# A change to a kernel

A Trainium2 kernel in Tile. Each change is traced through the code before it is run; then its result is given, and at the end why.

## The inputs

From the reference program:

~~~python
D_MODEL = 1024
BATCH = 1
SEQ = 512
DEPTH = 2
GRID_W = 64
CTX_LEN = 256
HEAD_DIM = 64
A_HEADS = (D_MODEL // HEAD_DIM) // 2
A_KV_HEADS = 2
A_WIDTH = A_HEADS * HEAD_DIM
B_HEADS = (D_MODEL // HEAD_DIM) // 2
B_WIDTH = B_HEADS * HEAD_DIM
DECAY_LORA = 64
ICLR_LORA = 64
GATE_LORA = 128
C_HEADS = D_MODEL // HEAD_DIM
C_KV_HEADS = 4
C_WIDTH = C_HEADS * HEAD_DIM
WINDOW = 128
Q_BLOCK = 128
D_FF = 2816
N_MOD = 9
ROPE_THETA = 10000.0
EPS = 1e-6
GN_EPS = 64e-5
NEG_BIG = -1e30
A_COLS = A_WIDTH + 2 * A_KV_HEADS * HEAD_DIM
A_SPLITS = (A_WIDTH, A_WIDTH + A_KV_HEADS * HEAD_DIM)
RWKV_COLS = 3 * B_WIDTH + 2 * DECAY_LORA + 2 * ICLR_LORA + GATE_LORA
RWKV_SPLITS = (B_WIDTH, 2 * B_WIDTH, 3 * B_WIDTH, 3 * B_WIDTH + 2 * DECAY_LORA,
               3 * B_WIDTH + 2 * DECAY_LORA + 2 * ICLR_LORA)
EVEN_COLS = A_COLS + RWKV_COLS
ODD_COLS = C_WIDTH + 2 * C_KV_HEADS * HEAD_DIM
ODD_SPLITS = (C_WIDTH, C_WIDTH + C_KV_HEADS * HEAD_DIM)
def setup_inputs(seed: int = 0) -> dict:
    key = jax.random.key(seed)
    ks = iter(jax.random.split(key, 32))
    nrm = lambda shape, s: s * jax.random.normal(next(ks), shape, jnp.float32)
    uni = lambda shape, lo, hi: jax.random.uniform(next(ks), shape, jnp.float32, lo, hi)
    n_even = (DEPTH + 1) // 2
    n_odd = DEPTH // 2
    D = D_MODEL
    return {
        "x": nrm((BATCH, SEQ, D), 1.0),
        "c": nrm((BATCH, D), 1.0),
        "ctx": nrm((BATCH, CTX_LEN, D), 1.0),
        "c_ctx": nrm((D,), 1.0),
        "w_mod": nrm((DEPTH, D, N_MOD * D), 0.5 * D ** -0.5),
        "b_mod": nrm((DEPTH, N_MOD * D), 0.02),
        "ffn_in": nrm((DEPTH, 2, D, 2 * D_FF), D ** -0.5),
        "ffn_out": nrm((DEPTH, 2, D_FF, D), D_FF ** -0.5),
        "even_w_in": nrm((n_even, D, EVEN_COLS), D ** -0.5),
        "even_w_out": nrm((n_even, A_WIDTH + B_WIDTH, D), (A_WIDTH + B_WIDTH) ** -0.5),
        "q_gain": 1.0 + nrm((n_even, HEAD_DIM), 0.05),
        "k_gain": 1.0 + nrm((n_even, HEAD_DIM), 0.05),
        "rwkv_mu": uni((n_even, 2, RWKV_COLS), 0.0, 0.5),
        "rwkv_w0": uni((n_even, 2, B_WIDTH), -4.0, 1.0),
        "rwkv_w2": nrm((n_even, 2, DECAY_LORA, B_WIDTH), 0.1),
        "rwkv_a0": nrm((n_even, 2, B_WIDTH), 0.5),
        "rwkv_a2": nrm((n_even, 2, ICLR_LORA, B_WIDTH), 0.1),
        "rwkv_g2": nrm((n_even, GATE_LORA, B_WIDTH), GATE_LORA ** -0.5),
        "rwkv_k_k": 0.85 + nrm((n_even, B_WIDTH), 0.05),
        "rwkv_k_a": 1.0 + nrm((n_even, B_WIDTH), 0.05),
        "rwkv_r_k": nrm((n_even, B_HEADS, HEAD_DIM), 0.1),
        "rwkv_gn_w": 1.0 + nrm((n_even, B_WIDTH), 0.05),
        "rwkv_gn_b": nrm((n_even, B_WIDTH), 0.02),
        "odd_w_in": nrm((n_odd, D, ODD_COLS), D ** -0.5),
        "odd_w_out": nrm((n_odd, C_WIDTH, D), C_WIDTH ** -0.5),
        "sink": nrm((n_odd, C_HEADS), 1.0),
        "final_gain": 1.0 + nrm((D,), 0.05),
    }
def setup_inputs(seed=0):
    import zlib
    import numpy as np
    out = dict(_drawn_inputs(seed))
    spreads = {}
    factors = {'q_gain': 8.0,
     'k_gain': 8.0,
     'rwkv_w2': 4.328,
     'rwkv_k_k': 6.825,
     'rwkv_k_a': 5.184,
     'rwkv_gn_w': 8.0,
     'rwkv_gn_b': 32.859,
     'sink': 8.0}
    for name, (base, spread) in spreads.items():
        noise = np.random.default_rng([zlib.crc32(name.encode()), seed]).standard_normal(out[name].shape)
        drawn = base * np.exp(spread * noise) if base else spread * noise
        out[name] = __import__('jax').numpy.asarray(drawn.astype(out[name].dtype))
    for name, factor in factors.items():
        out[name] = (out[name] * factor).astype(out[name].dtype)
    return out
~~~

## The kernel

This version passes the check below. Parts that the changes do not touch are left out, as marked.

~~~python
import itertools
import math
from contextlib import ExitStack, nullcontext
from types import SimpleNamespace
import numpy as np
import concourse.bass as bass
import concourse.tile as tile
from concourse import mybir
F32 = mybir.dt.float32
F32R = mybir.dt.float32r
I32 = mybir.dt.int32
AF = mybir.ActivationFunctionType
# ... lines 13 to 16 left out
P = 128
D = 1024
KD = 8
NL = 512
NC = 256
# ... lines 22 to 25 left out
NEG = -1e30
# ... lines 27 to 43 left out
        self.name, self.T = name, T
        self.done = set()
        self.h, self.g = "h" + name, "pL" if name == "L" else "gC"
    def use(self, wp, tp, banks, acc=None, lock=False):
        self.wp, self.tp, self.banks, self.acc, self.lock = wp, tp, itertools.cycle(banks), acc, lock
class Kernel:
    def __init__(self, tc, aps, stop=None):
        self.tc, self.nc, self.aps, self.stop = tc, tc.nc, aps, stop
        self.L, self.C = Stream("L", NL), Stream("C", NC)
        self.tasks, self.spare, self.parts, self.queue = [], [], None, []
        self.open = self.pause = False
        self.free, self.jobs, self.early, self.due = [], [], [], None
# ... lines 56 to 58 left out
    def t(self, pool, shape, tag, dtype=F32, **kw):
        return pool.tile(shape, dtype, tag=tag, name=tag, **kw)
    def small(self, tag, bufs, pool=None):
        return self.t(pool or self.tp, [P, 256], tag, bufs=bufs)
    def bank(self, tag="d"):
        n = 512 * self.sbanks if tag == "s" else 512
        return self.ps.tile([P, n], F32, tag=tag, name=tag, bufs=self.banks[tag])[:, :512]
# ... lines 66 to 72 left out
    def pair(self, s, tag, dtype=F32R):
        if tag == "hC":
            if not self.spare:
                x = self.t(self.ap, [P, 2, 2, s.T], tag, dtype)
                self.spare = [(x[:, i, 0], x[:, i, 1]) for i in (1, 0)]
            return self.spare.pop()
        x = self.t(self.ap, [P, 2, s.T], tag, dtype)
        return x[:, 0], x[:, 1]
    def split(self, src, hi, lo, eng=None):
        self.nc.scalar.activation(hi, src, AF.Copy)
        (eng or self.nc.vector).tensor_tensor(lo, src, hi.bitcast(F32), op=ALU.subtract)
    def weights(self, src, n, s):
        nc, pool = self.nc, s.wp
        out = []
        for c in range(0, n, 512):
            w = min(512, n - c)
            if self.early:
                raw = self.early.pop(0)
            else:
                raw = self.t(pool, [P, 512], "raw", bufs=4 if pool is self.wp else 3)
                nc.sync.dma_start(raw[:, :w], src[:, c : c + w])
            hi = self.t(pool, [P, 512], "whi", F32R, bufs=3)
            lo = self.t(pool, [P, 512], "wlo", F32R, bufs=3)
            self.split(raw[:, :w], hi[:, :w], lo[:, :w])
            out += [(hi[:, i : i + P], lo[:, i : i + P]) for i in range(0, w, P)]
        return out
    def mm3(self, out, w, mh, ml, first, last):
        mm = self.nc.tensor.matmul
        mm(out, w[0], mh, start=first, stop=False)
        mm(out, w[0], ml, start=False, stop=False)
        mm(out, w[1], mh, start=False, stop=last)
    def go(self, gen):
        try:
            while True:
                next(gen)
        except StopIteration as e:
            return e.value
    def spawn(self, gen):
        self.parts.append([0.5, self.clock, gen])
    def later(self, gen):
        if self.parts is None:
            self.go(gen)
        else:
            self.queue.append(gen)
# ... lines 117 to 123 left out
    def rest(self):
        if self.pause:
            yield "rest"
    def merge(self, *gens, keep=None):
        gens += (keep,) if keep else ()
        self.parts, self.clock = [[rank, 0.0, gen] for rank, gen in enumerate(gens)], 0.0
        owed = 0.0
        with self.tc.manual_schedule(engines={mybir.EngineType.PE}):
            while self.parts:
                self.pause = keep is not None and len(self.parts) == 1
                ready = [p for p in self.parts if p[1] <= self.clock]
                if not ready:
                    self.clock = min(p[1] for p in self.parts)
                    continue
                p = min(ready, key=lambda p: p[0])
                if keep is not None and owed > 0:
                    p = next((q for q in ready if q[2] is keep), p)
                try:
                    with self.tc.high_priority(self.urgent[p[2]]) if p[2] in self.urgent else nullcontext():
                        step = next(p[2])
                except StopIteration:
                    self.parts.remove(p)
                    continue
                if step == "rest":
                    if len(self.parts) == 1:
                        break
                elif step is None:
                    p[1] = self.clock + 0.2
                else:
                    self.clock += step[0]
                    owed = min(owed + self.share * step[0], 2) - (step[0] if p[2] is keep else 0)
                    p[1] = self.clock + step[1] * 1.32
        self.parts, self.pause = None, False
# ... lines 157 to 160 left out
    def background(self, n):
        self.credit = min(self.credit + n, 5)
        for _ in range(min(int(self.credit), len(self.tasks) + 1) if self.started else 0):
            self.credit -= 1
            rest, self.due = self.due, self.tasks.pop(0)() if self.tasks else None
            if rest:
                rest()
    def load(self, pool, name, shape):
        x = self.t(pool, shape, name)
        self.nc.scalar.dma_start(x, self.aps[name])
        return x
    def constants(self):
        nc, cp = self.nc, self.cp
        self.par = par = self.load(cp, "par", [P, NPAR + 1])
        self.ident = self.load(cp, "ident", [P, P])
# ... lines 176 to 178 left out
        for i, v in enumerate((EPS, GN_EPS, -0.5)):
            nc.vector.memset(self.cols[:, i : i + 1 if i < 2 else 6], v)
        self.eps, self.gneps, self.mhalf = self.cols[:, 0:1], self.cols[:, 1:2], self.cols[:, 2:6]
        self.bones = self.load(cp, "bones", [P, P])
        self.ident2 = self.t(cp, [P, 64], "ident2")
        for q in (slice(0, 64), slice(64, 128)):
# ... lines 185 to 190 left out
        nc.vector.tensor_tensor(self.mu, par[:, C_MU0 : C_MU0 + 15], par[:, C_MU1 : C_MU1 + 15], op=ALU.add)
        ts(self.mu, self.mu, -1.0, 1.0, op0=ALU.mult, op1=ALU.add)
        self.half = self.t(cp, [P, 16], "half")
        ts(self.half, par[:, C_W0 : C_W0 + 16], 0.5, None, op0=ALU.mult)
        self.ka1 = self.t(cp, [P, 4], "ka1")
        ts(self.ka1, par[:, C_KA : C_KA + 4], -1.0, 1.0, op0=ALU.mult, op1=ALU.add)
        self.mods = {(l, s): self.t(cp, [P, 9, KD], f"mod{l}{s.name}") for l in (0, 1) for s in (self.L, self.C)}
    def silu2(self, x, th):
        self.nc.scalar.activation(th, x, AF.Tanh, scale=0.5)
        self.nc.vector.scalar_tensor_tensor(x, th, 1.0, x, op0=ALU.add, op1=ALU.mult)
    def mod_load(self, l, n, tag):
# ... lines 202 to 235 stand in the diff
            if v and l == 1 and i >= 5:
                continue
            out = self.mods[l, s][:, i, ns]
            e = v and eng or nc.vector
            sl = slice(8 * i + ns.start, 8 * i + ns.stop)
            e.tensor_tensor(out, self.modacc[:, l, v, sl], self.bmod[:, l, sl], op=ALU.add)
            if i % 3 == 1:
                e.tensor_scalar(out, out, 1.0, None, op0=ALU.add)
            elif i in (2, 8):
# ... lines 245 to 252 stand in the diff
            out += [lambda i=i, n=n, m=m: task(i, n, m) for n in range(8 * i, 8 * i + 8, m)]
        return out
    def rstd(self, sums, n, scale, eps, thread="d"):
        r = self.t(self.tp, [P, 4], "r" + thread, bufs=2)[:, :n]
        self.nc.scalar.activation(r, sums, AF.Identity, scale=scale, bias=eps)
        self.nc.gpsimd.tensor_tensor(r, r, self.mhalf[:, :n], op=ALU.pow)
        return r
    def spread(self, out, r):
        m = out.shape[0]
        for a in range(out.shape[1] // P):
            self.nc.tensor.matmul(out[:, a * P : (a + 1) * P], r[a].to_broadcast([P, m]), self.ident, start=True, stop=True)
    def square(self, s, d, eng):
        if d == 0:
            s.sq = [s.acc()]
            x = s.sq[0]
        else:
            x = self.t(s.tp, [P, 512], "sq", bufs=2 if s.tp is self.tp else 1)[:, : s.T]
        self.nc.scalar.activation(x, s.X[d], AF.Square)
        if d == KD - 1:
            s.sq.append(x)
        elif d:
            eng.tensor_tensor(s.sq[0], s.sq[0], x, op=ALU.add)
    def rms(self, s):
        nc, nt = self.nc, s.T // P
        tag = None
        if s.lock:
            ps, tag = yield from self.scores()
            sums, out = ps[:, 512 : 512 + nt], ps[:, : s.T]
        else:
            sums = self.bank_of(s)[:, :nt]
            out = self.bank_of(s)[:, : s.T]
        for a in range(nt):
            for i, x in enumerate(s.sq):
                nc.tensor.matmul(sums[:, a : a + 1], x[:, a * P : (a + 1) * P], self.ones, start=i == 0, stop=i == 1)
        r = self.rstd(sums, nt, 1.0 / D, self.eps, s.name)
        yield 0.43 * nt, 1.5
        self.spread(out, [r[:, a : a + 1] for a in range(nt)])
        yield 0.22 * nt, 0.4
        return out, tag
    def head_rms(self, ps, sq, scale, eps, thread, wide=None):
        nc = self.nc
        for a in (0, 1):
            nc.tensor.matmul(ps[:, 256 + 2 * a : 258 + 2 * a], sq[:, a * P : (a + 1) * P], self.bones[:, 0:P:64], start=True, stop=True)
        r = self.rstd(ps[:, 256:260], 4, scale, eps, thread)
# ... lines 297 to 301 left out
        else:
            nc.scalar.activation(wide.rearrange("p (a c) -> p a c", c=64), r.unsqueeze(2).to_broadcast([P, 4, 64]), AF.Copy)
# ... lines 304 to 308 left out
    def modulate(self, s, l, i, k, r, out):
        nc, m = self.nc, self.mods[l, s]
        shift, scale = m[:, i, k : k + 1], m[:, i + 1, k : k + 1]
        if k % 2 == 0:
            s.x = self.pair(s, s.g, F32)
        x = s.x[k % 2]
        nc.vector.scalar_tensor_tensor(x, s.X[k], scale, r, op0=ALU.mult, op1=ALU.mult)
        nc.scalar.activation(out[0], x, AF.Identity, bias=shift)
        nc.vector.scalar_tensor_tensor(out[1], x, shift, out[0].bitcast(F32), op0=ALU.add, op1=ALU.subtract)
    def norm_mod(self, s, l, i):
        out = [self.pair(s, s.h) for _ in range(KD)]
        yield 0, 1.7
        r, tag = yield from self.rms(s)
        for k in range(KD):
            self.modulate(s, l, i, k, r, out[k])
            yield 0, s.T / 450
        if tag:
            self.free.append(tag)
        yield 0, 1
        return out
    def ffn(self, l, f, streams, hs=None, bg=(0, 0), into=None):
        nc, aps = self.nc, self.aps
        i0 = 0 if f == 0 else 6
        start = hs is not None
        if hs is None:
            hs = {}
            for s in streams:
                hs[s] = yield from self.norm_mod(s, l, i0)
        win, wout = aps["ffn_in"][l, f], aps["ffn_out"][l, f]
        alone = len(streams) == 1
        ws = streams[0]
        for m0, part in PARTS:
            G = {s: [] for s in streams}
            for mi in range(part):
                pt = {}
                for s in streams:
                    if s is self.L:
                        pt[s] = (self.bank_of(s), self.bank_of(s))
                    else:
# ... lines 348 to 370 stand in the diff
                    nc.scalar.activation(a, pg, AF.Tanh, scale=0.5)
                    nc.vector.scalar_tensor_tensor(a, a, 1.0, pg, op0=ALU.add, op1=ALU.mult)
                    nc.vector.tensor_tensor(a, a, pu, op=ALU.mult)
                    G[s].append(self.pair(s, s.g))
                    self.split(a, *G[s][mi])
                if alone:
                    yield from self.rest()
            last = m0 + part == NM
            for ss in [(s,) for s in streams[::-1]] if last else [streams]:
                X = {s: s.X for s in ss}
                if last and into and self.L in ss:
                    self.L.X = yield from into()
                for d in range(KD):
                    w = self.weights(wout[d][:, m0 * P : (m0 + part) * P], part * P, ws)
                    for s in ss:
                        po = self.bank_of(s)[:, : s.T]
                        for mi in range(part):
                            self.mm3(po, w[mi], *G[s][mi], mi == 0, mi == part - 1)
                        yield s.T * part / 800, 0
                        gate = self.mods[l, s][:, i0 + 2, d : d + 1]
                        nc.vector.scalar_tensor_tensor(s.X[d], po, gate, X[s][d], op0=ALU.mult, op1=ALU.add)
                        if last:
                            self.square(s, d, nc.gpsimd)
                    self.background(bg[1])
                    if alone:
                        yield from self.rest()
                if last:
                    ss[0].done.add((l, f))
    def project(self, src, hs, s, use, wait=False):
        w = self.weights(src, 1024, s)
        pt = self.bank_of(s)[:, : s.T]
        for k in range(KD):
            self.mm3(pt, w[k], *hs[k], k == 0, k == KD - 1)
            if k % 2 and k < KD - 1:
# ... lines 405 to 407 left out
        post = use(pt)
# ... lines 409 to 411 left out
        yield from self.rest()
    def project2(self, jobs, hs, s):
        pts = [self.bank_of(s)[:, : s.T] for _ in jobs]
        for k0 in (0, 4):
            for (src, _), pt in zip(jobs, pts):
                w = self.weights(src[:, k0 * P :], 512, s)
                for k in range(k0, k0 + 4):
                    self.mm3(pt, w[k - k0], *hs[k], k == 0, k == KD - 1)
                    if k % 2:
                        yield s.T / 400, 0
        for (_, use), pt in zip(jobs, pts):
            post = use(pt)
# ... lines 424 to 426 left out
        yield from self.rest()
    def w_out(self, src, os, s, l, part=slice(0, KD)):
        n = part.stop - part.start
        for d in range(KD):
            w = self.weights(src[d][:, part.start * P : part.stop * P], n * P, s)
            pt = self.bank_of(s)[:, : s.T]
            for k in range(n):
                self.mm3(pt, w[k], *os[part.start + k], k == 0, k == n - 1)
# ... lines 435 to 437 left out
            self.nc.vector.scalar_tensor_tensor(s.X[d], pt, gate, s.X[d], op0=ALU.mult, op1=ALU.add)
            if part.stop == KD:
                self.square(s, d, self.nc.gpsimd)
            yield from self.rest()
    def block_sum(self, x, thread):
        ps = self.bank(thread)[:, :256]
        self.nc.tensor.matmul(ps, self.bones, x, start=True, stop=True)
        return ps
    def rotate(self, x, off):
        nc = self.nc
        sw = self.small("sw", 2)
        sl = slice(off, off + 256)
# ... lines 450 to 453 left out
    def keys(self, x, row, kh, kl):
        nc = self.nc
        src = x[row : row + 64]
        nc.scalar.activation(kh[0:64], src, AF.Copy)
        nc.scalar.activation(kh[64:128], src, AF.Copy)
        hb = kh[row : row + 64].bitcast(F32)
        nc.vector.tensor_tensor(kl[0:64], src, hb, op=ALU.subtract)
        nc.vector.tensor_tensor(kl[64:128], src, hb, op=ALU.subtract)
    def queries(self, x):
        out = []
        for half, r, o in ((0, 0, 64), (1, 64, 0)):
            q = self.t(self.rp, [P, 256], f"q{half}", F32R, bufs=self.qbufs)
            self.nc.scalar.activation(q[r : r + 64], x[r : r + 64], AF.Copy)
            self.nc.vector.tensor_tensor(q[o : o + 64], x[r : r + 64], q[r : r + 64].bitcast(F32), op=ALU.subtract)
            out.append(q)
        return out
    def tokens(self, pt, out):
        nc = self.nc
        xs = []
        for off in range(0, pt.shape[1], 256):
            xs.append(self.small("x", 4))
            nc.scalar.activation(xs[-1], pt[:, off : off + 256], AF.Copy)
        return self.tokens2(xs, out)
    def tokens2(self, xs, out):
        nc = self.nc
        yield 0, 1
        if self.banks.get("o"):
            ps, tag = self.bank("o"), None
# ... lines 482 to 489 left out
        if tag:
            self.free.append(tag)
# ... lines 492 to 512 left out
    def a_prepare(self, s, pt, gain, ys, use=None):
# ... lines 514 to 532 left out
    def a_heads(self, q, kv, keys, V, dst):
# ... lines 534 to 537 left out
        for h in (0, 1):
            n = 0
            for kh, kl in keys:
                T = kh.shape[1]
# ... lines 542 to 555 left out
        nc, T = self.nc, s.T
        mu0, mu1 = (self.par[:, b + c : b + c + 1] for b in (C_MU0, C_MU1))
        nc.scalar.activation(f, pt, AF.Copy, scale=self.mu[:, c : c + 1])
        nc.vector.scalar_tensor_tensor(f[:, 1:], pt[:, : T - 1], mu0, f[:, 1:], op0=ALU.mult, op1=ALU.add)
        nc.vector.scalar_tensor_tensor(f[:, : T - 1], pt[:, 1:], mu1, f[:, : T - 1], op0=ALU.mult, op1=ALU.add)
    def rwkv_keys(self, u, off):
# ... lines 562 to 564 left out
        sq = self.small("xg", 1)
# ... lines 566 to 569 left out
    def rwkv_prepare(self, u):
# ... lines 571 to 605 left out
        act(tw, tw, AF.Exp, scale=0.5 * DECAY)
# ... lines 607 to 618 left out
        u.A = A = u.tile()
        gt(b24(A[:, :, 0]), two4(u.nkk), prv, op=ALU.mult)
        gt(b24(A[:, :, 1]), two4(u.r), cur, op=ALU.mult)
        for e, q, _ in HALVES:
# ... lines 623 to 627 left out
    def rwkv_inverse(self, u):
        nc, BK, A, t0 = self.nc, u.BK, u.A, u.t0
        tt, mm, act = nc.vector.tensor_tensor, nc.tensor.matmul, nc.scalar.activation
        PL = u.tile().rearrange("p (z b) a t -> p z (b a t)", z=2)
        PT, LV = b8(PL[:, 0]), PL[:, 1]
        u.PT, u.LV = PT, b8(LV)
        act(PT, self.ident2.unsqueeze(1).to_broadcast([P, 8, 64]), AF.Copy)
        u.X = X = (u.tile(), u.tile())
# ... lines 636 to 647 left out
        T = b8(self.wide("ta"))
# ... lines 649 to 653 left out
        ps = self.bank("g")
        same = t0[0] == t0[1]
# ... lines 656 to 707 left out
    def rwkv_blocks(self, u, S, Sout):
        nc, rp, W, A, X, PT, UV, tok = self.nc, self.rp, u.W, u.A, u.X, u.PT, u.UV, u.tok
# ... lines 710 to 763 left out
    def rwkv_read(self, j, g2, y, r, k, v, sg, out):
# ... lines 765 to 769 left out
        sq = self.small("xy", 2)
        nc.scalar.activation(sq, y, AF.Square)
        yield 0.4, 1.2
        ps = self.bank("c")
        rms = self.head_rms(ps, sq, 1.0 / 64, self.gneps, "g")
# ... lines 775 to 785 left out
    def even_features(self, s, hs):
        nc, win = self.nc, self.aps["even_in"]
# ... lines 788 to 804 left out
    def even_qkv(self, s, hs):
        nc, win = self.nc, self.aps["even_in"]
# ... lines 807 to 816 left out
        def last():
            yield from self.project(win[3], hs, s, queries(3), wait=True)
            self.later(self.mark(s, "qkv"))
        return [
            self.project(win[4], hs, s, lambda pt: self.a_prepare(
                s, pt, self.par[:, C_KG : C_KG + 1], [self.small("x", 4) for _ in offs], keys), wait=True),
            self.project(win[5], hs, s, lambda pt: self.tokens(pt, self.V[:, t0 : t0 + s.T // P]), wait=True),
            *(self.project(win[i], hs, s, queries(i), wait=True) for i in range(3)),
# ... lines 825 to 830 left out
        while not all(name in s.done for s, name in conds):
            yield None
    def even_attend(self, s):
        tiles = range(6) if s is self.L else range(4, 6)
# ... lines 835 to 926 left out
    def odd_keys(self, s, hs):
        nc, win = self.nc, self.aps["odd_in"]
        s.K = {}
        def place():
            if s is self.C:
                return self.pair(s, "aC")
            x = self.t(self.ap, [P, 2, 2, NC], "hC", F32R)
            return [x[:, z].rearrange("p a t -> p (a t)") for z in (0, 1)]
        def keys(c):
            def use(pt):
                for kv in (0, 1):
                    s.K[2 * c + kv] = place()
                for off in range(0, s.T, 256):
                    x = self.small("x", 4)
                    nc.scalar.activation(x, pt[:, off : off + 256], AF.Copy)
# ... lines 942 to 946 left out
        jobs = [(win[8 + c], keys(c)) for c in (0, 1)]
        jobs += [(win[10 + c], lambda pt, c=c: self.tokens(pt, s.V[:, c])) for c in (0, 1)]
        yield from self.project2(jobs[:2], hs, s)
        yield from self.project2(jobs[2:], hs, s)
    def odd_queries(self, hs):
        nc, win, L = self.nc, self.aps["odd_in"], self.L
        L.o = []
        def heads(i):
            def use(pt):
                L.o.append(self.pair(L, "pL"))
                x = flat(self.t(self.ap, [P, 2, NC], "gC"))
                xs = [x[:, off : off + 256] for off in (0, 256)]
                nc.scalar.activation(x, pt, AF.Copy)
# ... lines 960 to 963 left out
        def rows(i, xs):
            for h, x in enumerate(xs):
# ... lines 966 to 972 left out
                for n in (0, 1):
                    sl = slice(256 * h + P * n, 256 * h + P * n + P)
                    job = i, 2 * h + n, [z[:, n * P : n * P + P] for z in q], [z[:, sl] for z in L.o[i]]
                    pairs.append(SimpleNamespace(job=job, pT=[None, None], st=None))
                order = ((0, 0), (1, 0), (1, 1), (0, 1)) if h else ((0, 0), (0, 1), (1, 0), (1, 1))
                self.jobs += [SimpleNamespace(pair=pairs[n], h=h) for n, h in order]
        for i in range(8):
            yield from self.project(win[i], hs, L, heads(i))
        self.later(self.mark(L, "queries"))
    def odd_attend(self):
        scored, turned = [], []
        while True:
# ... lines 985 to 987 left out
            if len(scored) > 1 or scored and not new:
                u = scored.pop(0)
                yield from self.c_turn(u)
                turned.append(u)
            if new:
                yield from self.c_scores(new)
                scored.append(new)
            if len(turned) > 1 or turned and not new:
                u = turned.pop(0)
                if u.h:
                    yield from self.c_values(u.pair)
            if not (self.jobs or scored or turned) and "queries" in self.L.done:
                return
    def c_scores(self, u):
        nc = self.nc
        i, qt, q, _ = u.pair.job
# ... lines 1004 to 1009 left out
        tiles = u.pair.tiles = [4, 5, 2, 3] if zeros else [*range(t0, t1 + 1), 4, 5]
        n = u.n = len(tiles) * P
        mask = self.win[:, (4, 3, 2, 0)[qt] * P :][:, :n]
        tag = "s" if n <= 512 else "s2"
        u.sc = self.ps.tile([P, 512 if n <= 512 else 1024], F32, tag=tag, name=tag, bufs=self.banks[tag])
        if u.pair.st is None:
            u.pair.st = self.t(self.rp, [P, 5, 2], "st", bufs=4)
        m, b, r, e, z = (u.pair.st[:, c, h : h + 1] for c in range(5))
        o = 0
        for k, src, w in keys:
            while w:
                x = min(w, 512 - o % 512)
                for y in (0, 1):
                    nc.tensor.matmul(u.sc[:, o : o + x], q[h], k[y][:, src : src + x], start=y == 0, stop=y == 1)
                o, src, w = o + x, src + x, w - x
        sc = u.sc[:, :n]
        stt = nc.vector.scalar_tensor_tensor
        nc.vector.tensor_tensor_reduce(sc, sc, mask, 1.0, NEG, op0=ALU.add, op1=ALU.max, accum_out=m)
        stt(b, m, -0.125, self.nsink[:, int(zeros), head : head + 1], op0=ALU.mult, op1=ALU.min)
        u.pr = self.t(self.rp, [P, self.width], "pr", bufs=4)
        nc.scalar.activation(u.pr[:, :n], sc, AF.Exp, scale=0.125, bias=b, accum_out=r)
# ... lines 1031 to 1035 left out
    def c_turn(self, u):
        p = u.pair
        p.pT[u.h] = self.turned(u.sc[:, : u.n], u.pr, u.n // P, u.h)
        yield u.n / 1200, 0
    def c_values(self, p):
        nc = self.nc
        i, qt = p.job[:2]
        c, o = i // 4, (i // 2 % 2) * 64
        r, e, z = (p.st[:, x] for x in (2, 3, 4))
        if qt == 3:
            nc.vector.scalar_tensor_tensor(e, z, self.par[:, NPAR : NPAR + 1], e, op0=ALU.mult, op1=ALU.add)
        nc.vector.tensor_tensor(r, r, e, op=ALU.add)
        nc.vector.reciprocal(r, r)
        y = self.t(self.rp, [P, P], "y", bufs=2)
        v = [(self.L.V[:, c, t] if t < 4 else self.C.V[:, c, t - 4])[:, o : o + 64] for t in p.tiles]
        self.values(self.bank("o"), p.pT, v, (r[:, 0:1], r[:, 1:2]), y)
# ... lines 1052 to 1108 stand in the diff
        L, C, go = self.L, self.C, self.go
        with ExitStack() as ctx:
            def pool(n, **k):
                return tc.tile_pool(name=n, reuse_waits="tile", **k)
            enter = ctx.enter_context
            self.cp, self.wp, self.tp = (enter(pool(n, bufs=1)) for n in ("cp", "wp", "tp"))
            self.ap = enter(tc.tile_pool(name="ap", bufs=8))
            dp = enter(tc.tile_pool(name="dp", bufs=1, space=DRAM))
            spill = {s: dp.tile([P, KD, s.T], F32, name="spill" + s.name) for s in (L, C)}
            def put(s, n):
                for k in range(KD):
                    nc.sync.dma_start(aps[n][k * P : (k + 1) * P], s.X[k])
# ... lines 1121 to 1123 left out
            def move(s, src=None, dst=None, engs=(nc.sync,), n=None):
                c = KD // len(s.tiles)
                n = n or c
                for i in range(0, KD, n):
                    x = s.tiles[i // c][:, i % c : i % c + n]
                    eng = engs[i // n % len(engs)]
                    if src is not None:
                        eng.dma_start(x, src[:, i : i + n])
                    else:
                        eng.dma_start(dst[:, i : i + n], x)
            T = self.t
            self.t = lambda p, shape, tag, dtype=F32, **kw: T(p, shape, tag, dtype, **(
                dict(bufs=AP_BUFS[tag]) if p is self.ap else kw))
            tile_C = lambda: [self.t(self.ap, [P, 4, NC], "xC") for _ in (0, 1)]
            self.pbufs, self.qbufs, self.sbanks, self.width = 1, 1, 2, 768
            with pool("ps", bufs=1, space=PSUM) as self.ps, pool("fp", bufs=1) as self.fp:
                self.banks = dict(d=5, g=3)
                acc = {s: lambda s=s: flat(self.t(self.ap, [P, 2, NC], "aC"))[:, : s.T] for s in (L, C)}
# ... lines 1142 to 1158 stand in the diff
                def into():
                    self.background(999)
                    return place(L, [self.t(self.ap, [P, 2, NL], "qL") for _ in range(4)])
                    yield
                def norm_C():
                    yield from self.wait((C, (0, 0)))
# ... lines 1165 to 1171 stand in the diff
            psm = enter(ExitStack())
            self.ps, self.banks, self.free = psm.enter_context(pool("psm", bufs=1, space=PSUM)), dict(d=2, g=2, c=1, y=1), ["s"]
            C.use(self.wp, self.tp, "d", acc[C])
            L.use(self.wp, self.tp, "d", lock=True)
            with pool("rp", bufs=1) as self.rp:
                rp = self.rp
                self.rope = self.load(rp, "rope", [P, 2, NL])
                self.gmask = self.load(rp, "gmask", [P, 2, P])
                self.reset = self.load(rp, "reset", [P, 256])
                self.pmask = self.t(rp, [P, 2, 6, 64], "pm8", mybir.dt.uint8)
                for d in (0, 1):
                    pm = self.t(self.wp, [P, 512], "raw", bufs=4)[:, :384]
                    nc.scalar.dma_start(pm, aps["pmask"][:, d].rearrange("p l t -> p (l t)"))
# ... lines 1185 to 1189 left out
                def norm_L():
                    L.hs = yield from self.norm_mod(L, 0, 3)
                    L.done.add("norm")
# ... lines 1193 to 1197 left out
                def dense():
                    self.share = 0.42
                    for x in self.even_features(C, C.hs):
                        yield from x
                    yield from self.wait((L, "norm"))
                    for x in self.even_qkv(C, C.hs):
                        yield from x
                    C.done.add("read")
                    qkv = self.even_qkv(L, L.hs)
                    yield from qkv.pop(0)
                    yield from self.wait((C, "unit0"))
                    for n, x in enumerate(self.even_features(L, L.hs)):
# ... lines 1210 to 1216 left out
                    C.X = place(C, tile_C())
                    move(C, src=spill[C])
# ... lines 1219 to 1221 left out
                    yield from self.ffn(0, 1, (C,))
                    yield from self.ffn(1, 0, (C,))
                    C.hs = yield from self.norm_mod(C, 1, 3)
                    self.prefer(rest, 1)
# ... lines 1226 to 1229 left out
                    self.prefer(rest, 1)
                    yield from self.odd_keys(C, C.hs)
# ... lines 1232 to 1234 left out
                rest = dense()
# ... lines 1236 to 1238 left out
                self.merge(norm_L(), chain, self.queued(), heads, keep=rest)
# ... lines 1240 to 1242 left out
            with pool("fp2", bufs=1) as self.fp:
                acc = lambda: self.t(self.fp, [P, NL], "acc")
                L.use(self.fp, self.fp, "gcgy", acc, lock=True)
                def into():
                    self.prefer(rest, -1)
                    return place(L, [self.t(self.ap, [P, 2, NL], "qL") for _ in range(4)])
                    yield
                def latents():
                    L.X = place(L, [self.t(self.fp, [P, KD, NL], "XL")])
                    move(L, src=spill[L], n=4)
# ... lines 1253 to 1255 left out
                    yield from self.ffn(0, 1, (L,))
                    if stop == "c":
                        return
                    yield from self.ffn(1, 0, (L,), into=into)
                    L.hs = yield from self.norm_mod(L, 1, 3)
                self.merge(latents(), rest)
# ... lines 1262 to 1265 left out
            with pool("ps3", bufs=1, space=PSUM) as self.ps, pool("rp1", bufs=1) as self.rp:
                self.banks, self.sbanks = dict(d=2, o=1, s=3, s2=1), 1
                L.use(self.wp, self.tp, "dsss")
                self.rope = self.load(self.rp, "rope", [P, 2, NL])
                self.win = self.load(self.rp, "win", [P, 7 * P])
                L.V = self.t(self.rp, [P, 2, 4, P], "V")
                def dense():
                    yield from self.odd_keys(L, L.hs)
                    L.use(self.wp, self.tp, "d")
                    yield from self.odd_queries(L.hs)
                    self.open = False
                def out():
                    while self.outs < 16 or self.open:
                        yield None
                    yield from self.w_out(aps["odd_out"], L.o, L, 1, slice(0, 4))
                self.open = True
                self.ahead = self.outs = 0
                self.merge(self.odd_attend(), self.queued(), dense(), out())
                if stop == "mix1":
                    for i in range(8):
                        for z in (0, 1):
                            nc.sync.dma_start(aps["oL"][z, i], L.o[i][z].bitcast(F32))
                    return
            with pool("ps4", bufs=1, space=PSUM) as self.ps, pool("fp3", bufs=1) as self.fp:
                self.banks = dict(d=8)
                L.use(self.wp, self.tp, "d", acc)
                go(self.w_out(aps["odd_out"], L.o, L, 1, slice(4, 8)))
                go(self.ffn(1, 1, (L,)))
                r, _ = go(self.rms(L))
                for k in range(KD):
                    x = L.X[k]
                    nc.vector.scalar_tensor_tensor(x, x, self.par[:, C_FG + k : C_FG + k + 1], r, op0=ALU.mult, op1=ALU.mult)
                    nc.sync.dma_start(aps["out"][k * P : (k + 1) * P], x)
AP_BUFS = dict(hL=8, pL=8, xC=2, hC=4, gC=8, aC=4, qL=4)
def host_constants():
# ... lines 1301 to 1312 left out
    for d in (0, 1):
        for lv, m in enumerate((1, 2, 4, 8, 16, 32)):
# ... lines 1315 to 1319 left out
    zero = np.zeros((P, 2 * P))
    win = np.concatenate([zero, np.where(k >= q, 0.0, NEG), zero[:, :P], np.where(k <= q, 0.0, NEG), zero], 1)
    reset = np.ones((P, 256))
    reset[:, ::64] = 0.0
    bones = np.kron(np.eye(2), np.ones((64, 64)))
    c = dict(rope=rope, gmask=gm, pmask=pm, win=win, reset=reset, bones=bones,
             ident=np.eye(P))
    return {k: np.ascontiguousarray(v, dtype=f) for k, v in c.items()}
def layout(I):
    A = {k: np.asarray(v) for k, v in I.items()}
# ... lines 1330 to 1336 stand in the diff
    o["ffn_in"] = A["ffn_in"].reshape(2, 2, KD, P, 2, NM, P).transpose(0, 1, 5, 3, 4, 2, 6).reshape(2, 2, NM, P, 2048)
    o["ffn_out"] = A["ffn_out"].reshape(2, 2, NM, P, KD, P).transpose(0, 1, 4, 3, 2, 5).reshape(2, 2, KD, P, NM * P)
    chunk = lambda w: w.reshape(KD, P, w.shape[1] // P, P).transpose(2, 1, 0, 3).reshape(w.shape[1] // P, P, D)
    o["even_in"], o["odd_in"] = chunk(A["even_w_in"][0]), chunk(A["odd_w_in"][0])
    o["even_out"], o["odd_out"] = chunk(A["even_w_out"][0]), chunk(A["odd_w_out"][0])
    o["lora"] = np.stack([A["rwkv_w2"][0].reshape(P, 4, P), A["rwkv_a2"][0].reshape(P, 4, P),
                          A["rwkv_g2"][0].reshape(P, 4, P)], 2).transpose(1, 0, 2, 3)
    col = lambda v: v.reshape(-1, P).T
    par = [np.tile(A["q_gain"][0], 2)[:, None], np.tile(A["k_gain"][0], 2)[:, None],
           col(A["rwkv_mu"][0, 0]), col(A["rwkv_mu"][0, 1]), col(A["rwkv_w0"][0].reshape(-1)), col(A["rwkv_a0"][0].reshape(-1)),
           col(A["rwkv_k_k"][0]), col(A["rwkv_k_a"][0]), col(A["rwkv_r_k"][0].reshape(-1)), col(A["rwkv_gn_w"][0]),
           col(A["rwkv_gn_b"][0]), np.broadcast_to(A["sink"][0][None], (P, 16)), col(A["final_gain"]),
# ... lines 1349 to 1351 left out
def kernel(**inputs):
# ... lines 1353 to 1356 left out
    aps = {n: nc.dram_tensor(n, a.shape, mybir.dt.from_np(a.dtype), kind="ExternalInput").ap() for n, a in arrays.items()}
    aps["out"] = nc.dram_tensor("out", (D, NL), F32, kind="ExternalOutput").ap()
    with tile.TileContext(nc) as tc:
        Kernel(tc, aps).run()
    r = run_bass_kernel_spmd(nc, [arrays], core_ids=[0])
    return np.ascontiguousarray(np.asarray(r.results[0]["out"]).T)[None]
~~~

## The check

Each version is built for the chip and then run in the instruction-level simulator with its race detector on. The run must end, and the outputs must be finite and agree with the reference within bounds. A version can fail by a data race, a semaphore race, a deadlock, NaN or inf, wrong values, a read of memory that it has not written, or a refusal by the build. The simulator fills memory that was never written with NaN and refuses most reads of bytes that still belong to an earlier tile. Tile gives a tile its slot at its first write; tiles of one tag take their slots in the order in which the code first writes them, while other ready work may be reordered; a deadlock over slots is found when the kernel is built. The race detector takes semaphore waits and drains, with what follows from them, as order. Queue order serves between TensorE's matmuls and transposes, except in the row-tile case below; on another engine it does not order a compute instruction's write after an earlier compute instruction's read, whatever the distance. It also counts as data races, when nothing orders them, two engines on one PSUM bank and 32-partition quadrant, reads included; two matmuls from different row tiles of one tiling mode into one bank and quadrant; and two Pool instructions in which different Q7 cores both read or both write the same 16 partitions, the cores being counted from each operand's start partition. A wait on an engine's compute instruction covers its earlier compute instructions. Most reads of SBUF or PSUM bytes last written under another tensor's name are refused, padding included.

## Change 1, to the kernel above

~~~diff
--- before.py
+++ after.py
@@ -202,34 +202,28 @@
         w = self.t(self.ap, [P, D], tag)
         self.nc.sync.dma_start(w, self.aps["wmod"][l, n])
         return w
-    def mod_chunk(self, l, n, w=None, pool=False):
-        nc = self.nc
-        if w is None:
-            w = self.mod_load(l, n, "qL")
-        bf = mybir.dt.bfloat16
+    def mod_chunk(self, l, n):
+        nc, w = self.nc, self.mod_load(l, n, "qL")
         for v in (0, 1):
-            out = self.modacc[:, l, v, n : n + 1]
             if v and l == 1 and n >= 40:
                 break
-            if v and pool:
-                prod = self.t(self.fp, [P, D], "prod", bufs=2)
-                nc.gpsimd.tensor_tensor(prod, w, self.cb[:, 1], op=ALU.mult)
-                return lambda: nc.scalar.activation(self.t(self.fp, [P, D], "junk2", bf), prod, AF.Copy, scale=0.5, accum_out=out)
-            nc.vector.scalar_tensor_tensor(self.t(self.fp, [P, D], "junk", bf), w, 0.5, self.cb[:, v], op0=ALU.mult, op1=ALU.mult,
-                                           accum_out=out)
-        return lambda: None
-    def mod_half(self, h, ws):
+            nc.vector.scalar_tensor_tensor(self.t(self.fp, [P, D], "junk", mybir.dt.bfloat16), w, 0.5, self.cb[:, v], op0=ALU.mult, op1=ALU.mult,
+                                           accum_out=self.modacc[:, l, v, n : n + 1])
+    def mod_quarter(self, q, ws, ps):
         nc = self.nc
-        ps = self.bank("g")
         for k, w in enumerate(ws):
             nc.tensor.matmul(ps[:2], self.cc[:, k], w, start=k == 0, stop=k == KD - 1)
         row = self.t(self.tp, [P, 512], "sq", bufs=2)[:2]
         nc.scalar.activation(row, ps[:2], AF.Copy, scale=0.5)
-        yield 7, 0.6
+        yield 3.4, 0.6
         for n in range(4):
             nc.tensor.transpose(ps[:, 2 * n : 2 * n + 2], row[:, n * P : (n + 1) * P], self.ident[:2, :2])
-        nc.vector.tensor_copy(self.modacc[:, 0, :, 4 * h : 4 * h + 4], ps[:, :8].rearrange("p (n v) -> p v n", v=2))
-        yield 0.5, 0
+        ks = slice(2 * q, 2 * q + 2)
+        acc = self.modacc[:, 0, :, : 2 * KD].rearrange("p v (i k) -> p v i k", i=2)[:, :, :, ks]
+        nc.vector.tensor_copy(acc, ps[:, :8].rearrange("p (i n v) -> p v i n", i=2, v=2))
+        for i in (0, 1):
+            self.mod_done(0, i, ks, nc.gpsimd if i else None)
+        yield 0.5, 0.4
     def mod_done(self, l, i, ns=slice(0, KD), eng=None):
         nc = self.nc
         for v, s in ((0, self.L), (1, self.C)):
@@ -245,8 +239,9 @@
                 e.tensor_scalar(out, out, 0.25, None, op0=ALU.mult)
     def mod_tasks(self, l, idx):
         def task(i, n, m):
-            rest = [self.mod_chunk(l, x) for x in range(n, n + m)]
-            return lambda: ([x() for x in rest], self.mod_done(l, i) if (n + m) % 8 == 0 else None)
+            for x in range(n, n + m):
+                self.mod_chunk(l, x)
+            return lambda: self.mod_done(l, i) if (n + m) % 8 == 0 else None
         out = []
         for i in idx:
             m = 2 if l == 1 and i >= 5 else 1
@@ -348,23 +343,27 @@
                         b = self.bank_of(s)
                         pt[s] = (b[:, :256], b[:, 256:])
                 w = {}
+                step = 2 if alone or start and not m0 + mi else 4
                 if streams == (self.L,):
-                    order = [(g, k, streams) for k, g in itertools.product((0, 4), (0, 1))]
-                elif start and not m0 + mi:
-                    order = [(0, 0, streams), (1, 0, streams[:1]), (0, 4, streams), (1, 0, streams[1:]), (1, 4, streams)]
+                    order = [(g, k, k + 4, streams) for k, g in itertools.product((0, 4), (0, 1))]
+                elif step == 2 and not alone:
+                    a, b = streams[:1], streams[1:]
+                    order = [(0, 0, 2, a), (1, 0, 2, a), (0, 2, 4, a), (1, 2, 4, a), (0, 0, 4, b),
+                             (0, 4, 6, a), (1, 4, 6, a), (0, 6, 8, a), (1, 6, 8, a), (0, 4, 8, b), (1, 0, 8, b)]
                 else:
-                    order = [(g, k, streams) for g, k in itertools.product((0, 1), (0, 4))]
-                for g, k0, ss in order:
-                    if ss[0] is ws:
-                        w[g, k0] = self.weights(win[m0 + mi][:, g * 1024 + k0 * P :], 512, ws)
-                    for k in range(k0, k0 + 4):
+                    order = [(g, k, k + 4, streams) for g, k in itertools.product((0, 1), (0, 4))]
+                for g, k0, k1, ss in order:
+                    for k in range(k0, k1):
+                        k4 = k // 4 * 4
+                        if (g, k4) not in w:
+                            w[g, k4] = self.weights(win[m0 + mi][:, g * 1024 + k4 * P :], 512, ws)
                         for s in ss:
                             while len(hs[s]) <= k:
                                 yield None
-                            self.mm3(pt[s][g], w[g, k0][k % 4], *hs[s][k], k == 0, k == KD - 1)
-                        if k % 4 == 3 or k % 2 and alone:
-                            self.background(bg[0])
-                            yield sum(s.T for s in ss) / 400 * (1 if alone else 2), 0
+                            self.mm3(pt[s][g], w[g, k4][k % 4], *hs[s][k], k == 0, k == KD - 1)
+                        if k % step == step - 1:
+                            self.background(bg[0] * step / 4)
+                            yield sum(s.T for s in ss) * step / 800, 0
                 for s in streams:
                     pg, pu = pt[s]
                     a = self.t(self.fp, [P, NL], "fL", bufs=1 if s.lock else 2) if s is self.L else self.small("x", 4)
@@ -1052,57 +1051,57 @@
         self.split(y, *p.job[3])
         self.outs += 1
         yield len(v) / 4, 0
-    def start(self, hs):
-        src, first, dma = self.aps["wmod0"], self.aps["ffn_in"][0, 0, 0], self.nc.sync.dma_start
-        ws = [self.mod_load(0, 8 + n, "pL") for n in range(4)]
-        w0 = []
-        for i in range(4):
-            x = self.t(self.ap, [P, 2, 512], "qL")
-            dma(x, src[:, 2 * i : 2 * i + 2, :512])
-            w0 += [x[:, 0], x[:, 1]]
-        for c in (0, 1024):
+    def start(self, hs, load_C):
+        L, C, nc = self.L, self.C, self.nc
+        src, first, dma = self.aps["wmod0"], self.aps["ffn_in"][0, 0, 0], nc.sync.dma_start
+        ap, fp, ws = self.ap, self.fp, [[] for _ in range(4)]
+        def squares(s):
+            sq = [x for _ in range(KD // 2) for x in self.pair(s, s.h, F32)]
+            for d in range(KD):
+                nc.scalar.activation(sq[d], s.X[d], AF.Square)
+                if 0 < d < KD - 1:
+                    nc.vector.tensor_tensor(sq[0], sq[0], sq[d], op=ALU.add)
+            s.sq = [sq[0], sq[-1]]
+        def load(q, homes):
+            for i, (pool, tag, n) in enumerate(homes):
+                x = self.t(pool, [P, D], tag, bufs=n).rearrange("p (k n) -> p k n", k=2)
+                dma(x, src[q, :, 2 * i : 2 * i + 2])
+                ws[q] += [x[:, 0], x[:, 1]]
+        def weights(c):
             self.early.append(self.t(self.wp, [P, 512], "raw", bufs=4))
             dma(self.early[-1], first[:, c : c + 512])
-        ws += [self.mod_load(0, 8 + n, "pL") for n in range(4, KD)]
-        for k in range(KD):
-            x = self.t(self.ap, [P, 512], "gC")
-            dma(x, src[:, k, 512:])
-            w0.append(x)
-        both = self.L, self.C
-        for s in both:
-            sq = [x for _ in range(KD // 2) for x in self.pair(s, s.h, F32)]
-            for d in range(KD):
-                self.nc.scalar.activation(sq[d], s.X[d], AF.Square)
-                if 0 < d < KD - 1:
-                    self.nc.vector.tensor_tensor(sq[0], sq[0], sq[d], op=ALU.add)
-            s.sq = [sq[0], sq[-1]]
-        norms, rs = [self.rms(s) for s in both], {}
-        yield next(norms[0])
-        due = []
-        for n, w in enumerate(ws):
-            due.append(self.mod_chunk(0, 8 + n, w, True))
-            if n:
-                due[n - 1]()
-        halves = [self.mod_half(h, w0[8 * h : 8 * h + 8]) for h in (0, 1)]
-        yield next(halves[0])
-        yield next(norms[1])
-        for h in (0, 1):
-            yield from halves[h]
-            if h:
-                due[-1]()
-            for i in (0, 1):
-                self.mod_done(0, i, slice(4 * h, 4 * h + 4), self.nc.gpsimd if i else None)
-            if not h:
-                for s, norm in zip(both, norms):
-                    rs[s], _ = yield from norm
-            for n in range(4 * h, 4 * h + 4):
-                for s in both:
-                    out = self.pair(s, s.h)
-                    self.modulate(s, 0, 0, n, rs[s], out)
-                    hs[s].append(out)
-            if not h:
-                next(halves[1])
-                yield 7, 1
+        squares(L)
+        load(0, [(ap, "qL", 4)] * 4)
+        weights(0)
+        weights(1024)
+        load_C()
+        load(1, [(ap, "pL", 8)] * 4)
+        weights(512)
+        weights(1536)
+        squares(C)
+        load(2, [(ap, "hL", 8)] * 4)
+        load(3, [(ap, "hC", 4)] * 2 + [(fp, "prod", 2)] * 2)
+        dma(self.cb, self.aps["cb"])
+        ps, rs = self.bank("d"), {}
+        quarters = [self.mod_quarter(q, ws[q], ps) for q in range(4)]
+        yield from quarters[0]
+        rs[L], _ = yield from self.rms(L)
+        def normed(s, q):
+            for n in (2 * q, 2 * q + 1):
+                out = self.pair(s, s.h)
+                self.modulate(s, 0, 0, n, rs[s], out)
+                hs[s].append(out)
+        for q in range(4):
+            normed(L, q)
+            yield 0, 2.2
+            if q < 3:
+                yield from quarters[q + 1]
+            if not q:
+                rs[C], _ = yield from self.rms(C)
+            normed(C, q)
+            yield 0, 0
+        for v in (0, 1):
+            self.silu2(self.cb[:, v], self.t(fp, [P, D], "prod", bufs=2))
         self.started = True
     def run(self):
         nc, tc, aps, stop = self.nc, self.tc, self.aps, self.stop
@@ -1142,17 +1141,14 @@
                 L.use(self.wp, self.tp, "d", acc[L])
                 C.use(self.wp, self.tp, "g", acc[C])
                 self.cb = self.t(self.fp, [P, 2, D], "cb")
-                nc.scalar.dma_start(self.cb, aps["cb"])
                 self.cc = self.load(self.cp, "cc", [P, KD, 2])
                 L.X = place(L, [self.t(self.fp, [P, KD, NL], "XL")])
                 C.X = place(C, tile_C())
-                for s, n, c in ((L, "xT", 2), (C, "cT", 4)):
-                    move(s, src=aps[n].rearrange("(k p) t -> p k t", p=P), n=c)
+                chunks = lambda n: aps[n].rearrange("(k p) t -> p k t", p=P)
+                move(L, src=chunks("xT"), n=2)
                 self.constants()
                 self.bmod = self.load(self.fp, "bmod", [P, 2, 72])
                 self.modacc = self.t(self.fp, [P, 2, 2, 72], "modacc")
-                for v in (0, 1):
-                    self.silu2(self.cb[:, v], self.t(self.fp, [P, D], "prod", bufs=2))
                 self.silu2(flat(self.cc), self.t(self.cp, [P, 2 * KD], "th"))
                 self.tasks = self.mod_tasks(0, range(2, 9)) + self.mod_tasks(1, range(9))
                 hs = {L: [], C: []}
@@ -1165,7 +1161,7 @@
                     if stop != "f1":
                         move(C, dst=spill[C])
                         C.hs = yield from self.norm_mod(C, 0, 3)
-                self.merge(self.start(hs), norm_C(), self.ffn(0, 0, (L, C), hs=hs, bg=(0.8, 1.6), into=into))
+                self.merge(self.start(hs, lambda: move(C, src=chunks("cT"), n=4)), norm_C(), self.ffn(0, 0, (L, C), hs=hs, bg=(0.8, 1.6), into=into))
                 if stop == "f1":
                     return put(L, "dL"), put(C, "dC")
                 move(L, dst=spill[L])
@@ -1330,7 +1326,7 @@
     o = host_constants()
     o["xT"], o["cT"] = A["x"][0].T, A["ctx"][0].T
     o["cc"] = np.stack([A["c"][0], A["c_ctx"]]).reshape(2, KD, P).transpose(2, 1, 0)
-    o["wmod0"] = A["w_mod"][0][:, :D].reshape(KD, P, D).transpose(1, 0, 2)
+    o["wmod0"] = A["w_mod"][0][:, : 2 * D].reshape(KD, P, 2, 4, 256).transpose(3, 1, 0, 2, 4).reshape(4, P, KD, 512)
     o["cb"] = np.broadcast_to(np.stack([A["c"][0], A["c_ctx"]])[None], (P, 2, D))
     o["wmod"] = A["w_mod"].reshape(2, D, 72, P).transpose(0, 2, 3, 1)
     o["bmod"] = A["b_mod"].reshape(2, 72, P).transpose(2, 0, 1)
~~~

### Trace

1. The hunks in order.
- `mod_chunk` loses the `pool` branch and its `prod`/`junk2` tiles. It always loads into tag `qL`.
- `mod_half` becomes `mod_quarter(q, ws, ps)`. It takes a shared PSUM bank, writes `modacc` for i = 0, 1 in columns `ks`, and calls `mod_done` itself.
- `mod_tasks` now defers only `mod_done`.
- `ffn` gets `step`, tuples `(g, k, k1, ss)`, and weights fetched lazily by `(g, k4)`.
- `start` is rewritten. It uses `qL`, `pL`, `hL`, `hC` and `prod` as homes for wmod0, loads C through a callback, queues four early `raw` tiles, does the `cb` DMA after these loads, and its silu at the end.
- `run` drops the early `cb` load and silu, and passes the C move as a lambda.
- `layout` reshapes `wmod0` to (4, P, 8, 512).

2. Layout against use. `w_mod[0][:, :2D]` reshaped (KD, P, 2, 4, 256) has row k·128+p and column i·1024+q·256+j. After the transpose it is [q, p, k, i·256+j]. `dma(x, src[q, :, 2 * i : 2 * i + 2])` moves [P, 2, 512] into a [P, 1024] tile viewed as (k n) with k=2. `ws[q]` thus gets eight [P, 512] operands in k order, and `self.cc[:, k]` is [P, 2] on the same rows. The product is row v, column i·256+j.

3. Transposes and copy. Block n = 0..3 goes to `ps[:, 2n:2n+2]`, and n = 2i+nn. `"p (i n v) -> p v i n"` has strides v 1, i 4, n 2. The destination is `modacc[:, 0, :, :16]` split (i k) and cut by `ks`: shape [P, 2, 2, 2], three free dims on each side. For q=3, ks is 6:8, so i=1 lands in columns 14, 15. `mod_done` reads `sl = 8*i + ns.start`, also 14:16. Values agree, and the 0.5 scale offsets the doubled silu of `cc`.

4. Does reusing one bank `ps` break accumulation or race? Each quarter opens with `start=k == 0`, and its eight matmuls complete the sum in ps[:2]. ACT reads it, the transposes overwrite eight columns, and DVE copies. The next quarter's matmuls come later in program order on the same tile, so Tile orders them after the copy. No other tile shares the bank.

5. PSUM slots, tag `d` = 5. First writes in order: `ps`, the L rms `sums`, its `out`, then two `pt[L]` for mi=0. That is five. mi=1 needs two more: `sums` is long released, and `ps` and `out` end with `start`, whose last `normed(L, 3)` is emitted before mi=0 can finish, since ffn waits on `len(hs[s]) <= k`. Tag `g` = 3: C's `sums`, `out`, and one `pt[C]`. It fits.

6. `pt[C]` holds both groups in one bank (`b[:, :256], b[:, 256:]`). The Trainium skill says a second opening matmul in the same bank and quadrants clears the first group's bits, so an open g=0 group would lose its sum. The C entries are (0,0,4,b), (0,4,8,b), (1,0,8,b): g=0 reaches k=7 before g=1 opens. L's halves have separate banks, so interleaving g is harmless there. The other C orders also finish g=0 first.

7. Weight slots: `whi` and `wlo` have 3 each, but mi=0 forms four pairs. Fetch order is (0,0), (1,0), (0,4), (1,4). The fourth is requested in entry (1,4,6,a); (0,0) was last read in (0,0,4,b), two entries earlier. (1,0) and (0,4), still needed by the final b entries, keep their slots. C's k = 0..3 in that b entry wait on `hs[C]`, which `start` supplies without needing any weights. No cycle. The early queue order 0, 1024, 512, 1536 matches the fetch order, and four `raw` slots hold all four.

8. `hL`, 8 slots. `squares(L)` takes four tiles and `load(2, ...)` four. Outputs k=0..3 reuse the squares' slots, which the rms sums release; k=4 is written in `normed(L, 2)`, after `quarters[2]` was emitted in trip q=1. k=6, 7 follow in q=3. Good.

9. `hC`, 4 slots. `squares(C)` takes four pairs, two tiles, leaving `spare` empty, so no F32 half leaks into the F32R outputs. `load(3)` takes two. C outputs use one tile per q. Tiles for q=0, 1 follow the C rms; the tile for q=2 needs a quarter-3 home, and `yield from quarters[q + 1]` in trip q=2 precedes `normed(C, 2)`.

10. `pL`, 8: four for quarter 1, four for `modulate`'s x at k = 0, 2, 4, 6. `qL`, 4: quarter 0, next used by background tasks. `prod`, 2: quarter 3 homes, then the two `th` tiles, requested after quarter 3. All releases are earlier in program order.

11. Are bytes written before read? C.X: `load_C()` precedes `squares(C)`, and norm_C waits for `(0, 0)`. `cb`: DMA in `start`, silu in place, then `started = True`; its readers are `mod_chunk` calls, which `background` gates on `self.started`. After `yield 0, 0` of the last trip, `start` has rank 0 and is resumed at once, so silu precedes the tasks. `mods` for ks come from `mod_done` in `mod_quarter(q)`, before `normed(·, q)`; q=0 is done before the loop.

12. Background credit. Once the four `qL` tiles that `into` makes for L.X are written, a leftover `mod_load` would wait on a slot that L.X holds. There are 56+56 tasks, and `background(999)` is capped at credit 5. PARTS is left out, so the total is compared instead. Old mi=0 gave 5 × 0.8 = 4. New mi=0 makes 16 calls of 0.4 = 6.4, with unstarted credit capped at 5, so at least 5 is available. Later trips in the two-stream case: step 4, four calls of 0.8, as before. The supply does not fall, so no extra task is left for after `into`. The alone calls printed have bg 0.

13. Engine legality. `mod_done` for v=1, i=1 runs on Pool with SBUF operands only. `modulate` has one PSUM input, r. Pool instructions all start at partition 0, so the cores match. `rearrange` on a fresh tile has a printed precedent in `u.tile().rearrange(...)`. SBUF shrinks by `junk2`; every reused home is 4 KiB, its slot's size.

14. Weighing. No fault was found. The riskiest new access is the fourth `whi` tile over three slots, closed by entry `(0, 0, 4, b)` standing before `(1, 4, 6, a)`; next is the shared C bank, closed by `(0, 4, 8, b), (1, 0, 8, b)`. The remaining doubt is the unseen lines and the slot order at build. The forecast is a pass.

Verdict before the run: it passes the check (chance of passing: 87 in 100).

### Result

The version passed the check. It also gave the right result on a Trainium2 chip.

## Why change 1 passed

A near version deadlocked:

~~~text
DeadlockException: Deadlock detected!
Tile whi_558 (needed by I-560, InstActivation from kernel.py::82) is waiting for a slot of tag 'whi' (without tag= or offset=, a tile's tag is its name) of pool 'wp' (bufs=3); all of that tag's slots are held by whi_262, whi_383, whi_393.
Tile raw_715 (needed by I-716, InstDMACopy from kernel.py::93) is waiting for a slot of tag 'raw' (without tag= or offset=, a tile's tag is its name) of pool 'wp' (bufs=4); all of that tag's slots are held by raw_556, raw_592, raw_628, raw_658.
[cut]
~~~

From that version to this one:

~~~diff
--- before.py
+++ after.py
@@ -1080,6 +1080,6 @@
         weights(1536)
         squares(C)
-        load(2, [(ap, "hC", 4)] * 2 + [(fp, "prod", 2)] * 2)
-        load(3, [(ap, "hL", 8)] * 4)
+        load(2, [(ap, "hL", 8)] * 4)
+        load(3, [(ap, "hC", 4)] * 2 + [(fp, "prod", 2)] * 2)
         dma(self.cb, self.aps["cb"])
         ps, rs = self.bank("d"), {}
~~~

The tightest place is who holds the eight `hL` slots. `squares(L)` takes four tiles and `load(2, [(ap, "hL", 8)] * 4)` four. Outputs k = 0..3 take the squares' slots. Output k = 4, in `normed(L, 2)`, needs a quarter-2 home, and `yield from quarters[q + 1]` at q = 1 has already put that quarter's matmuls in PE order.

The near version gave `hL` to quarter 3. Its matmuls come at q = 2, after `normed(L, 2)` and its `yield 0, 2.2`. In that pause `ffn` puts its k = 4 matmuls first in PE order. They need output 4, output 4 needs a slot that quarter 3's matmuls free, and those stand behind them on PE.

The message names the stall downstream. `whi_558` stands beside `raw_556`, one of four held `raw` tiles, so it is likely mi = 1's first fetch. The three holders are then likely the last three of mi = 0, held by stuck matmuls; the visible part has no `hL` line.

`hC` suits quarter 3: C's third output tile is written in `normed(C, 2)`, after `quarters[3]`. The deciding rule comes from the code: PE order is emission order under `manual_schedule`, and a slot frees only after its tile's last access, here a matmul's read.

The trace in hindsight. Step 8 decided it: "k=4 is written in `normed(L, 2)`, after `quarters[2]` was emitted in trip q=1" serves only because quarter 2 holds the `hL` homes, which the near version gave to quarter 3, and step 9 gives the matching reason for `hC`. The recounts hold: 4 + 4 of eight `hL` slots, 2 + 2 of four `hC` slots, 16 calls of 0.4 against five of 0.8, and 56 + 56 tasks. Step 14 ranked the `whi` rotation as riskiest; the near run's message does show `whi`, but likely as a consequence of the `hL` wait. Step 12 worked around the unprinted PARTS by comparing totals. The pass settles that doubt and the slot order at build; the chip run supports the values.

To carry over. When a change lends a rotating tag's slots to staged loads, check for each later tile of that tag that needs a borrowed slot that the borrower's last reader is emitted before the work that waits on that tile, especially on an engine kept in emission order.
